# A change to a kernel

A Trainium2 kernel in Tile for eight cores. Each change is traced through the code before it is run; then its result is given, and at the end why.

## The inputs

From the reference program:

~~~python
D_MODEL = 2048
BATCH = 1
SEQ = 256
DEPTH = 1
RET_HEADS = 8
RET_DK = 128
RET_DV = 256
RET_CHUNK = 128
ROPE_BASE = 10000.0
MOBA_HEADS = 16
MOBA_HD = 128
MOBA_BLOCK = 256
MOBA_TOPK = 3
MOBA_Q_CHUNK = 64
D_FF = 5632
CONV_WIDTH = 3
NORM_EPS = 1e-6
GN_EPS = 1e-5
RET_QK_W = RET_HEADS * RET_DK
RET_V_W = RET_HEADS * RET_DV
MOBA_W = MOBA_HEADS * MOBA_HD
IN_SPLITS = (RET_QK_W, RET_QK_W, RET_V_W, RET_V_W, MOBA_W, MOBA_W, MOBA_W, D_MODEL, D_MODEL)
IN_WIDTH = sum(IN_SPLITS)
IN_OFFSETS = [int(o) for o in np.cumsum(IN_SPLITS)[:-1]]
kernel_name = "hybrid_retention_moba_convffn_block"
_drawn_inputs = setup_float32
def setup_float32(seed: int = 0) -> dict:
    key = jax.random.key(0)
    ks = jax.random.split(key, 18)
    f32 = jnp.float32
    L, D = DEPTH, D_MODEL
    def nrm(k, shape, scale):
        return jax.random.normal(k, shape, f32) * scale
    return {
        "x": nrm(ks[0], (BATCH, SEQ, D), 1.0),
        "c": nrm(ks[1], (BATCH, D), 1.0),
        "ada_w": nrm(ks[2], (L, D, 6 * D), 0.01),
        "ada_b": nrm(ks[3], (L, 6 * D), 0.01),
        "mix_norm_pre": 1.0 + nrm(ks[4], (L, D), 0.05),
        "mix_norm_post": 1.0 + nrm(ks[5], (L, D), 0.05),
        "w_in": nrm(ks[6], (L, D, IN_WIDTH), D ** -0.5),
        "ret_w_o": nrm(ks[7], (L, RET_V_W, D), RET_V_W ** -0.5),
        "moba_w_o": nrm(ks[8], (L, MOBA_W, D), MOBA_W ** -0.5),
        "w_out": nrm(ks[9], (L, D, D), D ** -0.5),
        "ffn_norm_pre": 1.0 + nrm(ks[10], (L, D), 0.05),
        "ffn_norm_post": 1.0 + nrm(ks[11], (L, D), 0.05),
        "ffn_w_up": nrm(ks[12], (L, D, 2 * D_FF), D ** -0.5),
        "ffn_conv_w": nrm(ks[13], (L, CONV_WIDTH, 2 * D_FF), CONV_WIDTH ** -0.5),
        "ffn_conv_b": nrm(ks[14], (L, 2 * D_FF), 0.01),
        "ffn_w_down": nrm(ks[15], (L, D_FF, D), D_FF ** -0.5),
    }
def setup_float32(seed=0):
    import zlib
    import numpy as np
    out = dict(_drawn_inputs(seed))
    spreads = {}
    factors = {'ffn_conv_b': 7.379}
    for name, (base, spread) in spreads.items():
        noise = np.random.default_rng([zlib.crc32(name.encode()), seed]).standard_normal(out[name].shape)
        drawn = base * np.exp(spread * noise) if base else spread * noise
        out[name] = __import__('jax').numpy.asarray(drawn.astype(out[name].dtype))
    for name, factor in factors.items():
        out[name] = (out[name] * factor).astype(out[name].dtype)
    return out
def setup_inputs():
    return {k: jnp.asarray(v).astype(jnp.bfloat16) for k, v in setup_float32(0).items()}
~~~

## The kernel

This version passes the check below.

~~~python
import ml_dtypes
import numpy as np
import concourse.bass as bass
from concourse import mybir
BF = mybir.dt.bfloat16
F32 = mybir.dt.float32
ACT = mybir.ActivationFunctionType
ALU = mybir.AluOpType
G = [list(range(8))]
D = 2048
def input_shard_spec():
    return {}
def _tables():
    bf = ml_dtypes.bfloat16
    t = {}
    t["ident"] = np.eye(128, dtype=np.float32).astype(bf)
    inv = 10000.0 ** (-np.arange(64, dtype=np.float64) / 64)
    ang = inv[:, None] * np.arange(256)[None, :]
    cos, sin = np.cos(ang), np.sin(ang)
    t["rope"] = np.stack(
        [np.concatenate([cos, cos], 0), np.concatenate([sin, -sin], 0)], 1
    ).astype(np.float32).astype(bf)
    h = np.arange(8)
    logg = np.log1p(-np.exp2(-5.0 - h))
    j = np.arange(128)[:, None]
    i = np.arange(256)[None, :]
    diff = i - j
    dec = np.where(diff[None] >= 0, np.exp(np.maximum(diff, 0)[None] * logg[:, None, None]), 0.0)
    t["dec"] = (dec * 128 ** -0.5).astype(np.float32).astype(bf)
    q = np.arange(128)[:, None]
    k = np.arange(128)[None, :]
    t["cmask"] = np.where(k <= q, 0.0, -1e30).astype(np.float32).astype(bf)
    t["e16"] = np.tile(np.eye(16, dtype=np.float32), (8, 1)).astype(bf)
    grp = np.tile(np.eye(16, dtype=np.float32), (8, 8)) / 2048
    t["grp"] = grp
    return t
def kernel(tc, ins, outs):
    nc = tc.nc
    out = outs[0]
    T = {n: nc.inline_tensor(a, name="tbl_" + n) for n, a in _tables().items()}
    pid = nc.sync.partition_id()
    pida = nc.scalar.partition_id()
    pidg = nc.gpsimd.partition_id()
    bulk = []
    depth = [4]
    def after(i, j):
        tc.add_manual_dep(
            i.ins, j.ins.name,
            mybir.DependencyInfo(mybir.DependencyClass.Sync, mybir.DependencyReason.DATA), reason="order")
    def in_order(i, j):
        tc.add_manual_dep(
            i.ins, j.ins.name,
            mybir.DependencyInfo(mybir.DependencyClass.NoSync, mybir.DependencyReason.DATA), reason="order")
    def bulk_load(dst, src):
        i = nc.sync.dma_start(out=dst, in_=src)
        if len(bulk) >= depth[0]:
            after(i, bulk[-depth[0]])
        bulk.append(i)
        return i
    def xchg(moves, stream, **kw):
        outs_ = [m[0] for m in moves]
        with tc.collective(replica_groups=G, shared_outs=outs_, sems=1, stream=stream) as cc:
            (recv,) = cc.sems
            inc = 0
            for dst, src, kind, pat in moves:
                inc += cc.remote_dma_broadcast_einops(dst, src, remote_sem=recv, **{kind: pat}, **kw)
            trig = cc.last_trigger
            cc.wait_inc(recv, inc, acquire=outs_)
        return trig
    with (
        tc.sbuf_pool(name="cst", bufs=1) as cst,
        tc.sbuf_pool(name="wp", bufs=1) as wp,
        tc.sbuf_pool(name="big", bufs=1) as big,
        tc.sbuf_pool(name="sm", bufs=1) as sm,
        tc.psum_pool(name="pp", bufs=8) as pp,
        tc.manual_schedule(engines={mybir.EngineType.PE, mybir.EngineType.SP}),
    ):
        def ps(shape, dt=F32, name="ps"):
            return pp.tile(shape, dt, name=name, tag="ps")
        _n = [0]
        def st(shape, dt=F32, bufs=2, tag=None):
            _n[0] += 1
            return sm.tile(shape, dt, name=f"{tag}_{_n[0]}", tag=tag, bufs=bufs)
        def r4(shape, name):
            return big.tile(shape, BF, name=name, tag="r4", bufs=5)
        def wtile(tag="w", shape=(128, 16, 256), bufs=8):
            _n[0] += 1
            return wp.tile(list(shape), BF, name=f"{tag}_{_n[0]}", tag=tag, bufs=bufs)
        def kview(w):
            return w[0].rearrange("(t p) c -> p t c", p=128)
        def load_w(w, col, n=256):
            t = wtile()
            v = kview(w)
            for s in range(0, 16, 4):
                bulk_load(t[:, s:s + 4, :], v[:, s:s + 4, bass.ds(pid * n + col, n)])
            return t
        PC = cst.tile([16, 128], BF, name="PC")
        nc.scalar.dma_start(out=PC[:], in_=ins["c"][0].rearrange("(a b) -> a b", b=128))
        ident = cst.tile([128, 128], BF, name="ident")
        nc.scalar.dma_start(out=ident[:], in_=T["ident"][:])
        P1 = cst.tile([40, 128], BF, name="P1")
        ab = ins["ada_b"][0].rearrange("(s r j b) -> s (r j) b", s=6, r=8, j=2)
        nc.gpsimd.dma_start(out=P1[16:20, :], in_=ab[0:2, bass.ds(pidg * 2, 2), :])
        nc.gpsimd.dma_start(out=P1[20:24, :], in_=ab[3:5, bass.ds(pidg * 2, 2), :])
        nc.gpsimd.dma_start(out=P1[24:40, :], in_=ins["ffn_norm_pre"][0].rearrange("(a b) -> a b", b=128))
        nc.gpsimd.dma_start(out=P1[0:16, :], in_=ins["mix_norm_pre"][0].rearrange("(a b) -> a b", b=128))
        nhalf = cst.tile([128, 1], F32, name="nhalf")
        nc.vector.memset(nhalf[:], -0.5)
        warm = cst.tile([128, 1], F32, name="warm")
        nc.scalar.activation(warm[:], nhalf[:], ACT.Tanh)
        xt = [r4([128, D], f"xt{i}") for i in range(2)]
        def load_x(i):
            for c0 in (0, 1024):
                bulk_load(xt[i][:, c0:c0 + 1024], ins["x"][0, 128 * i:128 * (i + 1), c0:c0 + 1024])
        load_x(0)
        load_x(1)
        w_sc1 = load_w(ins["ada_w"], 2048)
        w_sh1 = load_w(ins["ada_w"], 0)
        w_mq = load_w(ins["w_in"], 6144)
        n_gate = len(bulk)
        w_mk = load_w(ins["w_in"], 8192)
        w_mv = load_w(ins["w_in"], 10240)
        w_rqk = wtile()
        for c0 in (0, 128):
            for k0 in (0, 8):
                bulk_load(w_rqk[:, k0:k0 + 8, c0:c0 + 128],
                          kview(ins["w_in"])[:, k0:k0 + 8, bass.ds(pid * 128 + 8 * c0, 128)])
        w_rv = load_w(ins["w_in"], 2048)
        w_rg = load_w(ins["w_in"], 4096)
        w_ga = load_w(ins["w_in"], 12288)
        w_gb = load_w(ins["w_in"], 14336)
        w_mo = load_w(ins["moba_w_o"], 0)
        w_ro = load_w(ins["ret_w_o"], 0)
        w_out = wtile(shape=(128, 2, D))
        for j in range(2):
            for c0 in (0, 1024):
                bulk_load(w_out[:, j, c0:c0 + 1024],
                          ins["w_out"][0][bass.ds(pid * 256 + 128 * j, 128), c0:c0 + 1024])
        w_g1 = load_w(ins["ada_w"], 2 * 2048)
        w_sc2 = load_w(ins["ada_w"], 4 * 2048)
        w_sh2 = load_w(ins["ada_w"], 3 * 2048)
        n_up = len(bulk)
        vu = kview(ins["ffn_w_up"])
        def load_up(ab_, c0, n, k0, k1):
            _n[0] += 1
            t = wp.tile([128, k1 - k0, n], BF, name=f"wu_{_n[0]}", tag="w", bufs=8)
            step = 1024 // n
            for k in range(k0, k1, step):
                ke = min(k + step, k1)
                bulk_load(t[:, k - k0:ke - k0, :], vu[:, k:ke, bass.ds(pid * 704 + ab_ * 5632 + c0, n)])
            return t
        wu0 = [load_up(ab_, 0, 256, 0, 16) for ab_ in range(2)]
        wu1 = [[None, None], [None, None]]
        for ab_ in range(2):
            for kk, (k0, k1) in enumerate(((0, 9), (9, 16))):
                wu1[ab_][kk] = load_up(ab_, 256, 448, k0, k1)
        wd = wp.tile([128, 6, D], BF, name="wd")
        nc.vector.memset(wd[64:128, 5, :], 0.0)
        for t in range(5):
            for c0 in (0, 1024):
                bulk_load(wd[:, t, c0:c0 + 1024], ins["ffn_w_down"][0][bass.ds(pid * 704 + 128 * t, 128), c0:c0 + 1024])
        bulk_load(wd[0:64, 5, :], ins["ffn_w_down"][0][bass.ds(pid * 704 + 640, 64), :])
        w_g2 = load_w(ins["ada_w"], 5 * 2048)
        ones = cst.tile([128, 128], F32, name="ones")
        nc.vector.memset(ones[:], 1.0)
        ones16 = cst.tile([128, 16], BF, name="ones16")
        nc.vector.memset(ones16[:], 1.0)
        def rstd_of(ssq, n, eps):
            v = st([128, 1], tag="rv", bufs=4)
            nc.vector.tensor_scalar(v[:], ssq, 1.0 / n, eps, op0=ALU.mult, op1=ALU.add)
            r = st([128, 1], tag="rr", bufs=6)
            nc.gpsimd.tensor_tensor(r[:], v[:], nhalf[:], op=ALU.pow)
            return r
        pt = ps([128, 64], BF)
        nc.tensor.transpose(pt[:, 0:16], PC[:], ident[0:16, 0:16])
        ct = cst.tile([128, 16], F32, name="ct")
        nc.vector.tensor_copy(ct[:], pt[:, 0:16])
        cth = cst.tile([128, 16], F32, name="cth")
        nc.scalar.activation(cth[:], ct[:], ACT.Tanh, scale=0.5)
        csl = cst.tile([128, 16], F32, name="csl")
        nc.vector.scalar_tensor_tensor(csl[:], cth[:], 1.0, ct[:], op0=ALU.add, op1=ALU.mult)
        c16 = cst.tile([128, 16], BF, name="c16")
        nc.vector.tensor_scalar(c16[:], csl[:], 0.5, None, op0=ALU.mult)
        cpad = cst.tile([128, 16, 32], BF, name="cpad")
        nc.vector.memset(cpad[:], 0.0)
        nc.vector.tensor_scalar(cpad[:, :, 0], csl[:], 0.5, None, op0=ALU.mult)
        def ada_rows(w, eng):
            p = ps([128, 256])
            for k in range(16):
                jj = k % 4
                nc.tensor.matmul(p[32 * jj:32 * jj + 32, :], cpad[:, k, :], w[:, k, :],
                                 start=(k < 4), stop=(k >= 12), tile_position=(0, 32 * jj))
            r = st([128, 256], BF, tag="og", bufs=2)
            if eng == "v":
                nc.vector.tensor_copy(r[:], p[:])
            else:
                nc.scalar.copy(r[:], p[:])
            return r
        uT = big.tile([128, 16, 256], BF, name="uT", tag="u8", bufs=1)
        pxs = [ps([128, 4, 256], BF) for _ in range(4)]
        def x_hat(i):
            s4 = st([128, 4], tag="xss", bufs=2)
            xh = r4([128, D], f"xh{i}")
            for c in range(2):
                b = 1024 * c
                nc.scalar.activation(xh[:, b:b + 512], xt[i][:, b:b + 512], ACT.Square, accum_out=s4[:, 2 * c:2 * c + 1])
                nc.vector.scalar_tensor_tensor(
                    xh[:, b + 512:b + 1024], xt[i][:, b + 512:b + 1024], 1.0, xt[i][:, b + 512:b + 1024],
                    op0=ALU.mult, op1=ALU.mult, accum_out=s4[:, 2 * c + 1:2 * c + 2])
            ss = st([128, 1], tag="xs1", bufs=2)
            nc.vector.reduce_sum(ss[:], s4[:], axis=mybir.AxisListType.X)
            r = rstd_of(ss[:], D, 1e-6)
            for b in (0, 1024):
                nc.vector.tensor_scalar(xh[:, b:b + 1024], xt[i][:, b:b + 1024], r[:], None, op0=ALU.mult)
            for k in range(16):
                nc.tensor.transpose(pxs[k // 4][:, k % 4, 128 * i:128 * i + 128], xh[:, 128 * k:128 * k + 128], ident[:])
        pm = ps([128, 4])
        def ada_cols(w, o, k0, k1, pm=pm):
            for k in range(k0, k1):
                for j_ in range(2):
                    nc.tensor.matmul(pm[:, o + j_:o + j_ + 1], w[:, k, 128 * j_:128 * j_ + 128], c16[:, k:k + 1],
                                     start=(k + o + j_ == 0), stop=(k + o + j_ == 18))
        zw = cst.tile([128, 512], BF, name="zw")
        nc.vector.memset(zw[:], 0.0)
        def warm_pe(n):
            p = ps([128, 512])
            for _ in range(n):
                nc.tensor.matmul(p[:], zw[:, 0:128], zw[:], start=True, stop=True)
        warm_pe(11)
        x_hat(0)
        ada_cols(w_sc1, 0, 0, 8)
        x_hat(1)
        ada_cols(w_sc1, 0, 8, 16)
        nc.tensor.transpose(pt[:, 24:64], P1[:], ident[0:40, 0:40])
        p1t = cst.tile([128, 40], F32, name="p1t")
        nc.vector.tensor_copy(p1t[:], pt[:, 24:64])
        ada_cols(w_sh1, 2, 0, 8)
        ada_cols(w_sh1, 2, 8, 16)
        warm_pe(5)
        def cols_of(dst, r):
            for j_ in range(2):
                nc.tensor.matmul(dst[:, j_:j_ + 1], r[:, 128 * j_:128 * j_ + 128], ones[:, 0:1], start=True, stop=True)
        mod1 = cst.tile([128, 4], F32, name="mod1")
        nc.vector.tensor_tensor(mod1[:, 0:2], pm[:, 0:2], p1t[:, 18:20], op=ALU.add)
        m1 = nc.vector.tensor_tensor(mod1[:, 2:4], pm[:, 2:4], p1t[:, 16:18], op=ALU.add)
        after(bulk[n_gate - 1], m1)
        ev1 = cst.tile([128, 8, 4], F32, name="ev1")
        xchg([(ev1[:], mod1[:], "repeat", "R p f -> S p R f")], "m")
        a1 = cst.tile([128, 16], F32, name="a1")
        sh1 = cst.tile([128, 16], F32, name="sh1")
        nc.vector.scalar_tensor_tensor(
            a1[:].rearrange("p (r j) -> p r j", j=2), ev1[:, :, 0:2], 1.0,
            p1t[:, 0:16].rearrange("p (r j) -> p r j", j=2), op0=ALU.add, op1=ALU.mult)
        nc.vector.tensor_copy(sh1[:].rearrange("p (r j) -> p r j", j=2), ev1[:, :, 2:4])
        for k in range(16):
            src = pxs[k // 4][:, k % 4, :]
            if k % 5 in (1, 3):
                nc.scalar.activation(uT[:, k, :], src, ACT.Identity, scale=a1[:, k:k + 1], bias=sh1[:, k:k + 1])
            else:
                nc.vector.tensor_scalar(uT[:, k, :], src, a1[:, k:k + 1], sh1[:, k:k + 1], op0=ALU.mult, op1=ALU.add)
        def table_load(out, in_):
            after(nc.gpsimd.dma_start(out=out, in_=in_), m1)
        rope = cst.tile([128, 2, 256], BF, name="rope")
        table_load(out=rope[:], in_=T["rope"][:])
        cmask = cst.tile([128, 128], BF, name="cmask")
        table_load(out=cmask[:], in_=T["cmask"][:])
        dec = cst.tile([128, 256], BF, name="dec")
        table_load(out=dec[:], in_=T["dec"][bass.ds(pidg, 1), :, :].rearrange("o p f -> p (o f)"))
        e16 = cst.tile([128, 16], BF, name="e16")
        table_load(out=e16[:], in_=T["e16"][:])
        grp = cst.tile([128, 128], F32, name="grp")
        table_load(out=grp[:], in_=T["grp"][:])
        rowb = cst.tile([16, 4, 256], BF, name="rowb")
        for n_, (nm, off) in enumerate((
                ("ada_b", 2 * 2048), ("mix_norm_post", 0), ("ada_b", 5 * 2048), ("ffn_norm_post", 0))):
            table_load(
                out=rowb[:, n_, :],
                in_=ins[nm][0:1][:, bass.ds(pidg * 256 + off, 256)].to_broadcast([16, 256]))
        xs = []
        for h in range(2):
            t = cst.tile([128, 256], BF, name=f"xs{h}")
            table_load(
                out=t[:], in_=ins["x"][0][bass.ds(pidg * 16 + 128 * h, 16), :].rearrange("a (c f) -> c a f", c=8))
            xs.append(t)
        P2 = cst.tile([44, 128], BF, name="P2")
        for w in range(3):
            for h in range(2):
                r0 = (w * 2 + h) * 5
                table_load(
                    out=P2[r0:r0 + 5, :],
                    in_=ins["ffn_conv_w"][0, w][bass.ds(pidg * 704 + h * 5632, 640)].rearrange("(a b) -> a b", b=128))
                table_load(
                    out=P2[40 + w:41 + w, 64 * h:64 * h + 64],
                    in_=ins["ffn_conv_w"][0, w:w + 1][:, bass.ds(pidg * 704 + h * 5632 + 640, 64)])
        for h in range(2):
            table_load(
                out=P2[30 + 5 * h:35 + 5 * h, :],
                in_=ins["ffn_conv_b"][0][bass.ds(pidg * 704 + h * 5632, 640)].rearrange("(a b) -> a b", b=128))
            table_load(
                out=P2[43:44, 64 * h:64 * h + 64],
                in_=ins["ffn_conv_b"][0:1][:, bass.ds(pidg * 704 + h * 5632 + 640, 64)])
        sel = cst.tile([128, 2, 32], BF, name="sel")
        nc.gpsimd.memset(sel[:], 0.0)
        for c in range(2):
            nc.gpsimd.tensor_copy(sel[:, c, 16 * c:16 * c + 16], e16[:])
        def projT(w, c0):
            p = ps([128, 256])
            for k in range(16):
                nc.tensor.matmul(p[:], w[:, k, c0:c0 + 128], uT[:, k, :], start=(k == 0), stop=(k == 15))
            return p
        def projN(w, i):
            p = ps([128, 256])
            for k in range(16):
                nc.tensor.matmul(p[:], uT[:, k, 128 * i:128 * i + 128], w[:, k, :], start=(k == 0), stop=(k == 15))
            return p
        mqT = big.tile([128, 2, 256], BF, name="mqT")
        mkT = big.tile([128, 2, 256], BF, name="mkT")
        mv = big.tile([128, 2, 256], BF, name="mv")
        o_m = big.tile([128, 2, 256], BF, name="o_m")
        sc = 128 ** -0.5
        def moba_s(hh, qi):
            n = 128 * (qi + 1)
            s = ps([128, n])
            nc.tensor.matmul(s[:], mqT[:, hh, 128 * qi:128 * qi + 128], mkT[:, hh, 0:n], start=True, stop=False)
            nc.tensor.matmul(s[:, n - 128:n], ident[:], cmask[:], start=False, stop=True)
            mx = st([128, 1], tag="mx", bufs=2)
            nc.vector.reduce_max(mx[:], s[:], axis=mybir.AxisListType.X)
            nmx = st([128, 1], tag="nmx", bufs=2)
            nc.vector.tensor_scalar(nmx[:], mx[:], -sc, None, op0=ALU.mult)
            p = st([128, 256], BF, tag="pp", bufs=2)
            sm_ = st([128, 1], tag="psm", bufs=2)
            nc.scalar.activation(p[:, 0:n], s[:], ACT.Exp, scale=sc, bias=nmx[:], accum_out=sm_[:])
            ri = st([128, 1], tag="ri", bufs=2)
            nc.vector.reciprocal(ri[:], sm_[:])
            pn = st([128, 256], BF, tag="pn", bufs=4)
            nc.vector.tensor_scalar(pn[:, 0:n], p[:, 0:n], ri[:], None, op0=ALU.mult)
            return pn
        def moba_t(qi, pn):
            pT = ps([128, 2, 128], BF)
            for kb in range(qi + 1):
                nc.tensor.transpose(pT[:, kb, :], pn[:, 128 * kb:128 * kb + 128], ident[:])
            pTs = st([128, 2, 128], BF, tag="pTs", bufs=4)
            nc.scalar.copy(pTs[:, 0:qi + 1, :], pT[:, 0:qi + 1, :])
            return pTs
        def moba_o(hh, qi, pTs):
            o = ps([128, 128])
            for kb in range(qi + 1):
                nc.tensor.matmul(o[:], mv[:, kb, 128 * hh:128 * hh + 128], pTs[:, kb, :], start=(kb == 0), stop=(kb == qi))
            nc.scalar.copy(o_m[:, hh, 128 * qi:128 * qi + 128], o[:])
        def rope_of(p, dst):
            t1 = st([128, 256], tag="t256", bufs=10)
            t2 = st([128, 256], tag="t256", bufs=10)
            nc.vector.tensor_tensor(t1[:], p[:], rope[:, 0, :], op=ALU.mult)
            nc.vector.tensor_tensor(t2[0:64, :], p[64:128, :], rope[64:128, 1, :], op=ALU.mult)
            nc.vector.tensor_tensor(t2[64:128, :], p[0:64, :], rope[0:64, 1, :], op=ALU.mult)
            nc.vector.tensor_tensor(dst, t1[:], t2[:], op=ALU.add)
        rqT = big.tile([128, 256], BF, name="rqT")
        rkT = big.tile([128, 256], BF, name="rkT")
        rv = big.tile([128, 2, 256], BF, name="rv")
        rg = big.tile([128, 2, 256], BF, name="rg")
        pq = [ps([128, 256]) for _ in range(2)]
        for k in range(16):
            for hh in range(2):
                nc.tensor.matmul(pq[hh][:], w_mq[:, k, 128 * hh:128 * hh + 128], uT[:, k, :], start=(k == 0), stop=(k == 15))
        for hh in range(2):
            nc.scalar.copy(mqT[:, hh, :], pq[hh][:])
        for hh in range(2):
            nc.vector.tensor_copy(mkT[:, hh, :], projT(w_mk, 128 * hh)[:])
        nc.scalar.copy(mv[:, 0, :], projN(w_mv, 0)[:])
        pn = {}
        pn[0, 0] = moba_s(0, 0)
        pn[1, 0] = moba_s(1, 0)
        nc.scalar.copy(mv[:, 1, :], projN(w_mv, 1)[:])
        pn[0, 1] = moba_s(0, 1)
        pn[1, 1] = moba_s(1, 1)
        rope_of(projT(w_rqk, 0), rqT[:])
        pts = {}
        pts[0, 0] = moba_t(0, pn[0, 0])
        pts[1, 0] = moba_t(0, pn[1, 0])
        rope_of(projT(w_rqk, 128), rkT[:])
        pts[0, 1] = moba_t(1, pn[0, 1])
        pts[1, 1] = moba_t(1, pn[1, 1])
        moba_o(0, 0, pts[0, 0])
        moba_o(1, 0, pts[1, 0])
        nc.scalar.copy(rv[:, 0, :], projN(w_rv, 0)[:])
        moba_o(0, 1, pts[0, 1])
        moba_o(1, 1, pts[1, 1])
        om_all = big.tile([128, 8, 2, 256], BF, name="om_all")
        xchg([(om_all[:], o_m[:], "repeat", "R p j t -> S p R j t")], "m")
        nc.scalar.copy(rv[:, 1, :], projN(w_rv, 1)[:])
        sT0 = big.tile([128, 256], BF, name="sT0")
        sT1 = big.tile([128, 128], BF, name="sT1")
        p = ps([128, 256])
        nc.tensor.matmul(p[:], rkT[:, 0:128], rqT[:], start=True, stop=True)
        nc.vector.tensor_tensor(sT0[:], p[:], dec[:], op=ALU.mult)
        p = ps([128, 128])
        nc.tensor.matmul(p[:], rkT[:, 128:256], rqT[:, 128:256], start=True, stop=True)
        nc.vector.tensor_tensor(sT1[:], p[:], dec[:, 0:128], op=ALU.mult)
        for i in range(2):
            p = projN(w_rg, i)
            th = st([128, 256], tag="t256", bufs=10)
            nc.scalar.activation(th[:], p[:], ACT.Tanh, scale=0.5)
            nc.vector.scalar_tensor_tensor(rg[:, i, :], th[:], 1.0, p[:], op0=ALU.add, op1=ALU.mult)
        o_r = big.tile([128, 2, 256], BF, name="o_r")
        ogs = []
        for i in range(2):
            o = ps([128, 256])
            nc.tensor.matmul(o[:], sT0[:, 128 * i:128 * i + 128], rv[:, 0, :], start=True, stop=(i == 0))
            if i:
                nc.tensor.matmul(o[:], sT1[:], rv[:, 1, :], start=False, stop=True)
            bs = st([128, 6], tag="bs", bufs=2)
            nc.vector.bn_stats(bs[:], o[:])
            mv_ = st([128, 2], tag="mvv", bufs=2)
            nc.vector.bn_aggr(mv_[:], bs[:])
            r = rstd_of(mv_[:, 1:2], 1, 1e-5)
            rh = st([128, 1], tag="rh", bufs=2)
            nc.vector.tensor_scalar(rh[:], r[:], 0.5, None, op0=ALU.mult)
            oc = st([128, 256], tag="t256", bufs=10)
            nc.vector.tensor_scalar(oc[:], o[:], mv_[:, 0:1], rh[:], op0=ALU.subtract, op1=ALU.mult)
            og = st([128, 256], BF, tag="og", bufs=2)
            nc.vector.tensor_tensor(og[:], oc[:], rg[:, i, :], op=ALU.mult)
            ogs.append(og)
        sg = [big.tile([128, 2, 256], BF, name=nm) for nm in ("sa", "sb")]
        def gate_proj(q, j):
            p = projT((w_ga, w_gb)[q], 128 * j)
            th = st([128, 256], BF, tag="gth", bufs=2)
            nc.scalar.activation(th[:], p[:], ACT.Tanh, scale=0.5)
            nc.vector.tensor_scalar(sg[q][:, j, :], th[:], 0.5, 0.5, op0=ALU.mult, op1=ALU.add)
        gate_proj(0, 0)
        gate_proj(0, 1)
        for i in range(2):
            tp = ps([128, 2, 128], BF)
            for e in range(2):
                nc.tensor.transpose(tp[:, e, :], ogs[i][:, 128 * e:128 * e + 128], ident[:])
            nc.scalar.copy(o_r[:, :, 128 * i:128 * i + 128], tp[:])
        or_all = big.tile([128, 8, 2, 256], BF, name="or_all")
        xchg([(or_all[:], o_r[:], "repeat", "R p j t -> S p R j t")], "a")
        gate_proj(1, 0)
        gate_proj(1, 1)
        pt2 = ps([128, 44], BF)
        nc.tensor.transpose(pt2[:], P2[:], ident[0:44, 0:44])
        p2t = cst.tile([128, 44], F32, name="p2t")
        nc.vector.tensor_copy(p2t[:], pt2[:])
        cwb = cst.tile([128, 4, 11], F32, name="cwb")
        for w in range(4):
            src = p2t[:, 10 * w:10 + 10 * w]
            nc.vector.tensor_copy(cwb[:, w, 0:5], src[:, 0:5])
            nc.vector.tensor_scalar(cwb[:, w, 5:10], src[:, 5:10], 0.5, None, op0=ALU.mult)
            nc.vector.tensor_copy(cwb[0:64, w, 10:11], p2t[0:64, 40 + w:41 + w])
            nc.vector.tensor_scalar(cwb[64:128, w, 10:11], p2t[64:128, 40 + w:41 + w], 0.5, None, op0=ALU.mult)
        def grow(rows, dst, bi):
            p = ps([128, 256])
            nc.tensor.matmul(p[0:16, :], ones16[:], rows[:], start=True, stop=True)
            t = st([128, 256], tag="t256", bufs=10)
            nc.vector.scalar_tensor_tensor(t[0:16, :], p[0:16, :], 1.0, rowb[:, bi, :], op0=ALU.add, op1=ALU.add)
            return nc.vector.tensor_tensor(dst, t[0:16, :], rowb[:, bi + 1, :], op=ALU.mult)
        g1r = cst.tile([16, 256], F32, name="g1r")
        G1 = cst.tile([128, 256], F32, name="G1")
        g2r = cst.tile([16, 256], F32, name="g2r")
        G2 = cst.tile([128, 256], F32, name="G2")
        m2s = {}
        def mo(h, j):
            hs = slice(128 * h, 128 * h + 128)
            pm_ = ps([128, 128])
            for k in range(16):
                nc.tensor.matmul(pm_[:], w_mo[:, k, 128 * j:128 * j + 128], om_all[:, k // 2, k % 2, hs],
                                 start=(k == 0), stop=(k == 15))
            m2 = st([128, 128], tag="t128", bufs=8)
            nc.vector.tensor_tensor(m2[:], pm_[:], sg[1][:, j, hs], op=ALU.mult)
            m2s[h, j] = m2
        mg = [big.tile([128, 2, 128], BF, name=f"mg{h}") for h in range(2)]
        def ro(h, j, mid=None):
            hs = slice(128 * h, 128 * h + 128)
            pr = ps([128, 128])
            for k in range(16):
                nc.tensor.matmul(pr[:], w_ro[:, k, 128 * j:128 * j + 128], or_all[:, k // 2, k % 2, hs],
                                 start=(k == 0), stop=(k == 15))
                if k == 8 and mid:
                    mid()
            m1 = st([128, 128], tag="t128", bufs=8)
            nc.vector.tensor_tensor(m1[:], pr[:], sg[0][:, j, hs], op=ALU.mult)
            nc.vector.tensor_tensor(mg[h][:, j, :], m1[:], m2s[h, j][:], op=ALU.add)
        last_evac, last_trig = [None], [None]
        def rows_out(stat, wt, kn, nm, stream, mid=None, acts=(1, 3)):
            yp = r4([128, D], f"yp{nm}")
            for n_ in range(4):
                p = ps([128, 512])
                for k in range(kn):
                    nc.tensor.matmul(p[:], stat(k), wt[:, k, 512 * n_:512 * n_ + 512], start=(k == 0), stop=(k == kn - 1))
                    if mid and (n_, k) in mid:
                        mid[n_, k]()
                if n_ in acts:
                    e_ = nc.scalar.copy(yp[:, 512 * n_:512 * n_ + 512], p[:])
                else:
                    e_ = nc.vector.tensor_copy(yp[:, 512 * n_:512 * n_ + 512], p[:])
                last_evac[0] = e_
            rec = r4([128, D], f"rec{nm}")
            last_trig[0] = xchg([(rec[:], yp[:], "rearrange", "R (S a) f -> S (R a) f")], stream)
            return rec
        def sum_rows(rec, halves=False):
            y = ps([128, 256])
            order = [(0, 0), (0, 1), (1, 0), (1, 1), (0, 2), (0, 3), (1, 2), (1, 3)] if halves else [
                (e, q) for e in range(2) for q in range(4)]
            for e, q in order:
                c = 2 * q + e
                nc.tensor.matmul(y[32 * q:32 * q + 32, :], sel[:, e, :], rec[:, 256 * c:256 * c + 256],
                                 start=(e == 0), stop=(e == 1), tile_position=(0, 32 * q))
            return y
        def rstd_rows(y, dep=None, dve=None):
            scr = st([128, 256], BF, tag="scr3", bufs=4)
            sy = st([128, 1], tag="sy", bufs=2)
            nc.scalar.activation(scr[:], y[:], ACT.Square, accum_out=sy[:])
            pg = ps([128, 1])
            nc.tensor.matmul(pg[:], grp[:], sy[:], start=True, stop=True)
            v = st([128, 1], tag="rv", bufs=4)
            rv_ = nc.vector.tensor_scalar(v[:], pg[:], 1e-6, None, op0=ALU.add)
            if dve:
                in_order(rv_, dve)
            r = st([128, 1], tag="rr", bufs=6)
            pw = nc.gpsimd.tensor_tensor(r[:], v[:], nhalf[:], op=ALU.pow)
            if dep:
                in_order(pw, dep)
            return r
        zall = big.tile([128, 2, 8, 16, 16], BF, name="zall", tag="u8", bufs=1)
        x1r, ys = [None, None], [None, None]
        eps4 = cst.tile([128, 4], F32, name="eps4")
        nc.vector.memset(eps4[:], 0.0)
        nc.vector.memset(eps4[:, 0:1], 1e-6)
        nc.vector.memset(eps4[:, 3:4], 1e-6)
        xss = cst.tile([128, 2], F32, name="xss2")
        x1_op, g_op = {}, {}
        r2s = {}
        def resid0(dep=None):
            r = rstd_rows(ys[0], dep)
            g = st([128, 256], tag="t256", bufs=10)
            nc.vector.tensor_tensor(g[:], ys[0][:], G1[:], op=ALU.mult)
            x1_ = cst.tile([128, 256], F32, name="x1r0")
            x1_op[0] = nc.vector.scalar_tensor_tensor(x1_[:], g[:], r[:], xs[0][:], op0=ALU.mult, op1=ALU.add)
            x1r[0] = x1_
        def resid(h, dep=None, dve=None):
            y = ys[h]
            s4 = st([128, 4], tag="s4", bufs=2)
            scr = st([128, 256], BF, tag="scr3", bufs=4)
            nc.scalar.activation(scr[:], y[:], ACT.Square, accum_out=s4[:, 0:1])
            g = st([128, 256], tag="t256", bufs=10)
            g_op[h] = nc.vector.tensor_tensor(g[:], y[:], G1[:], op=ALU.mult)
            if dve:
                in_order(g_op[h], dve)
            scr = st([128, 256], BF, tag="scr3", bufs=4)
            nc.scalar.activation(scr[:], g[:], ACT.Square, accum_out=s4[:, 1:2])
            scr = st([128, 256], BF, tag="scr3", bufs=4)
            nc.vector.scalar_tensor_tensor(scr[:], g[:], 2.0, xs[h][:], op0=ALU.mult, op1=ALU.mult, accum_out=s4[:, 2:3])
            nc.vector.tensor_copy(s4[:, 3:4], xss[:, h:h + 1])
            pg = ps([128, 4])
            nc.tensor.matmul(pg[:], grp[:], s4[:], start=True, stop=True)
            v = st([128, 4], tag="v4", bufs=2)
            nc.vector.tensor_tensor(v[:], pg[:], eps4[:], op=ALU.add)
            r = st([128, 1], tag="rr", bufs=6)
            pw = nc.gpsimd.tensor_tensor(r[:], v[:, 0:1], nhalf[:], op=ALU.pow)
            if dep:
                in_order(pw, dep)
            t = st([128, 2], tag="v2", bufs=2)
            nc.vector.scalar_tensor_tensor(t[:, 0:1], v[:, 1:2], r[:], v[:, 2:3], op0=ALU.mult, op1=ALU.add)
            tv = nc.vector.scalar_tensor_tensor(t[:, 1:2], t[:, 0:1], r[:], v[:, 3:4], op0=ALU.mult, op1=ALU.add)
            r2 = st([128, 1], tag="rr", bufs=6)
            nc.gpsimd.tensor_tensor(r2[:], t[:, 1:2], nhalf[:], op=ALU.pow)
            r2s[h] = r2
            x1_ = cst.tile([128, 256], F32, name=f"x1r{h}")
            x1_op[h] = nc.vector.scalar_tensor_tensor(x1_[:], g[:], r[:], xs[h][:], op0=ALU.mult, op1=ALU.add)
            in_order(x1_op[h], tv)
            x1r[h] = x1_
        z_evac = {}
        def u2b(h):
            r2 = r2s[h]
            xn = st([128, 256], BF, tag="xn", bufs=2)
            nc.vector.tensor_scalar(xn[:], x1r[h][:], r2[:], None, op0=ALU.mult)
            tp = ps([128, 2, 128], BF)
            for j in range(2):
                nc.tensor.transpose(tp[:, j, :], xn[:, 128 * j:128 * j + 128], ident[:])
            z = st([128, 8, 2, 16], BF, tag="z", bufs=2)
            zt = st([128, 2, 8, 16], tag="t256", bufs=10)
            def per_feature(v):
                return v[:].rearrange("p (c j) -> p j c", j=2).unsqueeze(3).to_broadcast([128, 2, 8, 16])
            nc.vector.tensor_tensor(zt[:], tp[:].rearrange("p j (c a) -> p j c a", c=8), per_feature(a2), op=ALU.mult)
            z_evac[h] = nc.vector.tensor_tensor(z[:].rearrange("p c j a -> p j c a"), zt[:], per_feature(sh2), op=ALU.add)
            last_trig[0] = xchg([(zall[:, h].rearrange("p r k a -> p r (k a)"), z[:].rearrange("p c j a -> p (c j a)"),
                   "repeat", "R p f -> S p R f")], "ab"[h])
        rec1 = [None, None]
        mo(0, 0)
        mo(0, 1)
        ro(0, 0)
        ro(0, 1)
        mo(1, 0)
        rec1[0] = rows_out(lambda k: mg[0][:, k, :], w_out, 2, "w0", "a")
        after(bulk[n_up - 6], last_evac[0])
        for h in range(1, 2):
            scr = st([128, 256], BF, tag="scr3", bufs=4)
            in_order(nc.scalar.activation(scr[:], xs[h][:], ACT.Square, accum_out=xss[:, h:h + 1]), last_evac[0])
        mo(1, 1)
        r_g1 = ada_rows(w_g1, "v")
        def g1_out():
            after(bulk[n_up - 2], grow(r_g1, g1r[:], 0))
            xchg([(G1[:], g1r[:], "repeat", "R a f -> S (R a) f")], "m")
        ro(1, 0, g1_out)
        ys[0] = sum_rows(rec1[0])
        ro(1, 1, resid0)
        rec1[1] = rows_out(lambda k: mg[1][:, k, :], w_out, 2, "w1", "b", acts=(0, 1, 2))
        in_order(last_evac[0], x1_op[0])
        pm2 = ps([128, 4])
        warm_pe(2)
        r2s[0] = rstd_rows(x1r[0], last_trig[0])
        ada_cols(w_sc2, 0, 0, 16, pm2)
        ada_cols(w_sh2, 2, 0, 16, pm2)
        mod2 = cst.tile([128, 4], F32, name="mod2")
        nc.vector.tensor_tensor(mod2[:, 0:2], pm2[:, 0:2], p1t[:, 22:24], op=ALU.add)
        after(bulk[n_up + 2], nc.vector.tensor_tensor(mod2[:, 2:4], pm2[:, 2:4], p1t[:, 20:22], op=ALU.add))
        ev2 = cst.tile([128, 8, 4], F32, name="ev2")
        xchg([(ev2[:], mod2[:], "repeat", "R p f -> S p R f")], "m")
        a2 = cst.tile([128, 16], F32, name="a2")
        sh2 = cst.tile([128, 16], F32, name="sh2")
        nc.vector.scalar_tensor_tensor(
            a2[:].rearrange("p (r j) -> p r j", j=2), ev2[:, :, 0:2], 1.0,
            p1t[:, 24:40].rearrange("p (r j) -> p r j", j=2), op0=ALU.add, op1=ALU.mult)
        sh2_op = nc.vector.tensor_copy(sh2[:].rearrange("p (r j) -> p r j", j=2), ev2[:, :, 2:4])
        u2b(0)
        after(bulk[n_up + 4], z_evac[0])
        warm_pe(2)
        ys[1] = sum_rows(rec1[1])
        warm_pe(3)
        resid(1, last_trig[0], z_evac[0])
        warm_pe(4)
        gT = big.tile([128, 6, 256], BF, name="gT")
        nc.vector.memset(gT[64:128, 5, :], 0.0)
        hb = []
        for g in range(11):
            t = big.tile([128, 258], BF, name=f"hb{g}")
            nc.vector.memset(t[:, 0:2], 0.0)
            hb.append(t)
        def w_of(ab_, j, k):
            if j < 2:
                return wu0[ab_][:, k, 128 * j:128 * j + 128]
            kk, kr = (0, k) if k < 9 else (1, k - 9)
            n = 128 if j < 5 else 64
            return wu1[ab_][kk][:, kr, 128 * (j - 2):128 * (j - 2) + n]
        def up(g, t0, n, mid=None, k0=0, k1=16, p=None):
            if p is None:
                p = ps([128, n])
            for k in range(k0, k1):
                rhs = zall[:, t0 // 128, :, k, :] if n == 128 else zall[:, :, :, k, :]
                if k == 5 and mid:
                    mid()
                if g == 10:
                    for e in range(2):
                        nc.tensor.matmul(p[64 * e:64 * e + 64, :], w_of(e, 5, k), rhs,
                                         start=(k == 0), stop=(k == 15), tile_position=(0, 64 * e))
                else:
                    nc.tensor.matmul(p[:], w_of(g // 5, g % 5, k), rhs, start=(k == 0), stop=(k == 15))
            return p
        def conv(g, t0, n, p):
            o0 = 2 + t0
            nc.scalar.copy(hb[g][:, o0:o0 + n], p[:])
            c1 = st([128, 256], tag="t256", bufs=10)
            nc.scalar.activation(c1[:, 0:n], p[:], ACT.Identity, scale=cwb[:, 2, g:g + 1], bias=cwb[:, 3, g:g + 1])
            c2 = st([128, 256], tag="t256", bufs=10)
            nc.vector.scalar_tensor_tensor(c2[:, 0:n], hb[g][:, o0 - 1:o0 + n - 1], cwb[:, 1, g:g + 1], c1[:, 0:n],
                                           op0=ALU.mult, op1=ALU.add)
            c3 = st([128, 256], tag="c3", bufs=4)
            nc.vector.scalar_tensor_tensor(c3[:, 0:n], hb[g][:, o0 - 2:o0 + n - 2], cwb[:, 0, g:g + 1], c2[:, 0:n],
                                           op0=ALU.mult, op1=ALU.add)
            return c3
        gas = {}
        def up_a(j, t0, n, p=None):
            g = j if j < 5 else 10
            ca = conv(g, t0, n, up(g, t0, n) if p is None else p)
            m = 128 if j < 5 else 64
            th = st([128, 256], tag="t256", bufs=10)
            nc.scalar.activation(th[0:m, 0:n], ca[0:m, 0:n], ACT.Tanh, scale=0.5)
            g_ = st([128, 256], tag="fga", bufs=4)
            nc.vector.scalar_tensor_tensor(g_[0:m, 0:n], th[0:m, 0:n], 1.0, ca[0:m, 0:n], op0=ALU.add, op1=ALU.mult)
            gas[j, t0] = (g_, ca)
        def up_b(j, t0, n, p=None):
            g_, ca = gas[j, t0]
            if j < 5:
                cb_ = conv(5 + j, t0, n, up(5 + j, t0, n) if p is None else p)
                m = 128
            else:
                m = 64
                cb_ = st([128, 256], tag="t256", bufs=10)
                nc.scalar.copy(cb_[0:64, 0:n], ca[64:128, 0:n])
            nc.vector.tensor_tensor(gT[0:m, j, t0:t0 + n], g_[0:m, 0:n], cb_[0:m, 0:n], op=ALU.mult)
        p0 = up(0, 0, 128)
        p1 = up(1, 0, 128, lambda: u2b(1))
        after(bulk[n_up + 8], z_evac[1])
        up_a(0, 0, 128, p0)
        up_a(1, 0, 128, p1)
        up_b(0, 0, 128)
        up_b(1, 0, 128)
        up_a(0, 128, 128)
        up_a(1, 128, 128)
        up_b(0, 128, 128)
        up_b(1, 128, 128)
        for j in (2, 3, 4):
            up_a(j, 0, 256)
        p10 = up(10, 0, 256, k1=9)
        p7 = up(7, 0, 256, k1=9)
        up(10, 0, 256, k0=9, p=p10)
        up_a(5, 0, 256, p10)
        up_b(5, 0, 256)
        up_b(2, 0, 256, up(7, 0, 256, k0=9, p=p7))
        for j in (3, 4):
            up_b(j, 0, 256)
        yp2 = [r4([128, D], f"ypd{h}") for h in range(2)]
        rec2 = [r4([128, D], f"recd{h}") for h in range(2)]
        pd = {}
        def dn(h, n_, ks):
            if (h, n_) not in pd:
                pd[h, n_] = ps([128, 512])
            for k in ks:
                nc.tensor.matmul(pd[h, n_][:], gT[:, k, 128 * h:128 * h + 128], wd[:, k, 512 * n_:512 * n_ + 512],
                                 start=(k == 0), stop=(k == 4))
        def dn_evac(h, n_, eng):
            c0 = 512 * n_
            if eng == "av":
                nc.vector.tensor_copy(yp2[h][:, c0:c0 + 256], pd[h, n_][:, 0:256])
                nc.scalar.copy(yp2[h][:, c0 + 256:c0 + 512], pd[h, n_][:, 256:512])
            elif eng == "a":
                nc.scalar.copy(yp2[h][:, c0:c0 + 512], pd[h, n_][:])
            else:
                nc.vector.tensor_copy(yp2[h][:, c0:c0 + 512], pd[h, n_][:])
        def dn_send(h, c0, c1, stream):
            xchg([(rec2[h][:, c0:c1], yp2[h][:, c0:c1], "rearrange", "R (S a) f -> S (R a) f")], stream)
        fy = {}
        def fin_b(h, stream):
            y = fy[h]
            r = rstd_rows(y)
            g = st([128, 256], tag="t256", bufs=10)
            nc.vector.tensor_tensor(g[:], y[:], G2[:], op=ALU.mult)
            fin = st([128, 256], BF, tag="fin", bufs=2)
            nc.vector.scalar_tensor_tensor(fin[:], g[:], r[:], x1r[h][:], op0=ALU.mult, op1=ALU.add)
            fall = r4([128, D], f"fall{h}")
            xchg([(fall[:], fin[:], "repeat", "R (c a) f -> S (R a) (c f)")], stream, sizes={"c": 8})
            nc.sync.dma_start(out=out[0, 128 * h:128 * h + 128, :], in_=fall[:])
        KA = (0, 1, 2, 3, 5)
        dn(0, 0, KA)
        dn(0, 1, KA)
        dn(0, 0, (4,))
        dn_evac(0, 0, "v")
        dn(0, 1, (4,))
        dn_evac(0, 1, "a")
        dn(0, 2, KA + (4,))
        dn_evac(0, 2, "v")
        dn(0, 3, KA + (4,))
        dn_evac(0, 3, "av")
        dn_send(0, 0, 2048, "a")
        r_g2 = ada_rows(w_g2, "s")
        dn(1, 0, KA + (4,))
        dn_evac(1, 0, "a")
        grow(r_g2, g2r[:], 2)
        dn(1, 1, KA + (4,))
        dn_evac(1, 1, "v")
        xchg([(G2[:], g2r[:], "repeat", "R a f -> S (R a) f")], "m")
        dn_send(1, 0, 1024, "b")
        dn(1, 2, (0, 1))
        fy[0] = sum_rows(rec2[0])
        dn(1, 2, (2, 3, 5))
        fin_b(0, "m")
        dn(1, 2, (4,))
        dn_evac(1, 2, "a")
        dn(1, 3, KA + (4,))
        dn_evac(1, 3, "av")
        dn_send(1, 1024, 2048, "a")
        fy[1] = sum_rows(rec2[1], True)
        fin_b(1, "b")
~~~

## The check

Each version is built for the chip and then run in the instruction-level simulator with its race detector on. The run must end, and the outputs must be finite and agree with the reference within bounds. A version can fail by a data race, a semaphore race, a deadlock, NaN or inf, wrong values, a read of memory that it has not written, or a refusal by the build. The simulator fills memory that was never written with NaN and refuses most reads of bytes that still belong to an earlier tile. Tile gives a tile its slot at its first write; tiles of one tag take their slots in the order in which the code first writes them, while other ready work may be reordered; a deadlock over slots is found when the kernel is built.

## Change 1, to the kernel above

~~~diff
--- before.py
+++ after.py
@@ -2,6 +2,7 @@
 import numpy as np
 import concourse.bass as bass
 from concourse import mybir
+from concourse.libnrt import PhysicalAddress, get_dma_mask_from_physical, logical_to_physical_core_id
 BF = mybir.dt.bfloat16
 F32 = mybir.dt.float32
 ACT = mybir.ActivationFunctionType
@@ -712,24 +713,35 @@
         yp2 = [r4([128, D], f"ypd{h}") for h in range(2)]
         rec2 = [r4([128, D], f"recd{h}") for h in range(2)]
         pd = {}
-        def dn(h, n_, ks):
+        def dn(h, n_, ks, n=512):
             if (h, n_) not in pd:
-                pd[h, n_] = ps([128, 512])
+                pd[h, n_] = ps([128, n])
             for k in ks:
-                nc.tensor.matmul(pd[h, n_][:], gT[:, k, 128 * h:128 * h + 128], wd[:, k, 512 * n_:512 * n_ + 512],
+                nc.tensor.matmul(pd[h, n_][:], gT[:, k, 128 * h:128 * h + 128], wd[:, k, n * n_:n * n_ + n],
                                  start=(k == 0), stop=(k == 4))
         def dn_evac(h, n_, eng):
-            c0 = 512 * n_
-            if eng == "av":
-                nc.vector.tensor_copy(yp2[h][:, c0:c0 + 256], pd[h, n_][:, 0:256])
-                nc.scalar.copy(yp2[h][:, c0 + 256:c0 + 512], pd[h, n_][:, 256:512])
-            elif eng == "a":
-                nc.scalar.copy(yp2[h][:, c0:c0 + 512], pd[h, n_][:])
+            n = 512 if n_ < 4 else 256
+            if eng == "a":
+                nc.scalar.copy(yp2[h][:, n * n_:n * n_ + n], pd[h, n_][:])
             else:
-                nc.vector.tensor_copy(yp2[h][:, c0:c0 + 512], pd[h, n_][:])
+                nc.vector.tensor_copy(yp2[h][:, n * n_:n * n_ + n], pd[h, n_][:])
         def dn_send(h, c0, c1, stream):
             xchg([(rec2[h][:, c0:c1], yp2[h][:, c0:c1], "rearrange", "R (S a) f -> S (R a) f")], stream)
         fy = {}
+        fallD = [nc.dram_tensor(f"fall{h}", [128, D], BF) for h in range(2)]
+        def gather(dst, src, stream):
+            with tc.collective(replica_groups=G, shared_outs=[dst[:]], sems=1, stream=stream) as cc:
+                (recv,) = cc.sems
+                for arm in tc.SwitchCoreId([mybir.EngineType.Pool]):
+                    r = arm.logical % 8
+                    def phys(i):
+                        return logical_to_physical_core_id(arm.logical - r + i, arm.node_id_4)
+                    root = PhysicalAddress.from_phys(phys(0), node_id=arm.node_id_4)
+                    masks = [get_dma_mask_from_physical(phys(i), phys(0)) for i in range(8)]
+                    cc.remote_dma(dst[16 * r:16 * r + 16, :].rearrange("a (c f) -> c a f", c=8), src[:],
+                                  remote_sem=recv, pid=root.pnc, routing_id=root.rid, dma_engine_mask=masks[r])
+                    if r == 0:
+                        cc.wait_inc(recv, sum(bin(m).count("1") for m in masks), acquire=[dst[:]])
         def fin_b(h, stream):
             y = fy[h]
             r = rstd_rows(y)
@@ -737,10 +749,9 @@
             nc.vector.tensor_tensor(g[:], y[:], G2[:], op=ALU.mult)
             fin = st([128, 256], BF, tag="fin", bufs=2)
             nc.vector.scalar_tensor_tensor(fin[:], g[:], r[:], x1r[h][:], op0=ALU.mult, op1=ALU.add)
-            fall = r4([128, D], f"fall{h}")
-            xchg([(fall[:], fin[:], "repeat", "R (c a) f -> S (R a) (c f)")], stream, sizes={"c": 8})
-            nc.sync.dma_start(out=out[0, 128 * h:128 * h + 128, :], in_=fall[:])
-        KA = (0, 1, 2, 3, 5)
+            gather(fallD[h], fin, stream)
+            nc.sync.dma_start(out=out[0, 128 * h:128 * h + 128, :], in_=fallD[h][:])
+        KA = (0, 1, 5, 2, 3)
         dn(0, 0, KA)
         dn(0, 1, KA)
         dn(0, 0, (4,))
@@ -749,8 +760,9 @@
         dn_evac(0, 1, "a")
         dn(0, 2, KA + (4,))
         dn_evac(0, 2, "v")
-        dn(0, 3, KA + (4,))
-        dn_evac(0, 3, "av")
+        for n_ in (6, 7):
+            dn(0, n_, KA + (4,), 256)
+            dn_evac(0, n_, "va"[n_ - 6])
         dn_send(0, 0, 2048, "a")
         r_g2 = ada_rows(w_g2, "s")
         dn(1, 0, KA + (4,))
@@ -766,8 +778,9 @@
         fin_b(0, "m")
         dn(1, 2, (4,))
         dn_evac(1, 2, "a")
-        dn(1, 3, KA + (4,))
-        dn_evac(1, 3, "av")
+        for n_ in (6, 7):
+            dn(1, n_, KA + (4,), 256)
+            dn_evac(1, n_, "va"[n_ - 6])
         dn_send(1, 1024, 2048, "a")
         fy[1] = sum_rows(rec2[1], True)
         fin_b(1, "b")
~~~

### Trace

1. The diff, hunk by hunk.
 - Imports: three names from `concourse.libnrt`.
 - `dn`: a width `n=512`, which sizes the PSUM tile (tag "ps") and the `wd` column slice `n * n_:n * n_ + n`.
 - `dn_evac`: loses "av"; width is 512 for `n_ < 4`, else 256.
 - `fallD`: two DRAM tensors [128, 2048] in BF.
 - `gather`: one collective, one semaphore, an arm per core on Pool, a remote DMA to a root, and a wait in arm `r == 0`.
 - `fin_b`: drops the `fall` tile (tag "r4") and its broadcast; the output DMA reads `fallD[h]`.
 - `KA`: order becomes (0, 1, 5, 2, 3).
 - Calls: `dn(h, 3)` becomes `n_` 6 and 7 at width 256, evacuated by "v" and then "a".

2. Do the new indices cover the columns? For `n_ = 0, 1, 2` at 512 the slices are 0:512, 512:1024 and 1024:1536. For 6 at 256 the slice is 1536:1792, and for 7 it is 1792:2048. `wd` and `yp2` use the same numbers, because `dn_evac` derives 256 from `n_ >= 4`. Before `dn_send(0, 0, 2048, "a")`, all 2048 columns of `yp2[0]` are written. For h = 1, columns 0:1024 precede the first send, and 1024:1536, 1536:1792 and 1792:2048 precede the second. The dictionary keys (h, 6) and (h, 7) are new, so each gets its own tile.

3. Is accumulation intact? For `KA + (4,)` the sequence is 0, 1, 5, 2, 3, 4. `start=(k == 0)` is first and `stop=(k == 4)` is last. A [128, 256] F32 output is 1024 bytes per partition, inside a 2 KiB bank, and the two halves take separate slots. In `dn(0, 0, KA)` then `dn(0, 1, KA)`, both groups are open but in separate banks, so neither start clears the other's bits. `dn(1, 2, ...)` still runs 0, 1, then 2, 3, 5, then 4.

4. Is `gT[:, 5]` ready earlier? `up_b(5, 0, 256)` writes partitions 0:64 of slot 5, and `nc.vector.memset(gT[64:128, 5, :], 0.0)` writes the rest; `wd[64:128, 5, :]` is also zeroed. All are written in code before the first `dn`. `up_b(5)` precedes `up_b(2)`, so the new order waits for nothing later than before. Tile orders the read after its writers.

5. Could the PSUM slots deadlock? One more "ps" tile per half is requested. At the worst point `pd[1, 2]`, `fy[0]` and the `pg` of `fin_b(0)` live together with a few tiles awaiting evacuation. `pd[1, 2]` closes after `fin_b(0)` is traced, and its closing matmul needs only slot 4 of `gT`. `fy[0]` is held until G2 is ready. G2 comes from `grow(r_g2, ...)`, traced earlier on PE. After that come `pd[1, 6]`, `pd[1, 7]`, `fy[1]` and `pg`: with `pd[1, 2]`, `fy[0]` and the earlier `pg`, seven live tiles at most, within eight slots. No cycle appears.

6. Slots of "r4": two fewer tiles. `recd1` is now the last. Nothing new waits for a slot, and the removed `fall` wait on older r4 tiles goes with the tile. SBUF use does not grow.

7. Does the gather put data in the right place? The source `fin` has partition 16c + a: `sum_rows` gives chunk c = 2q + e to partitions 32q + 16e. The destination is rows 16r:16r+16, viewed as "a (c f) -> c a f" with c = 8, so its order is c, a, f = 8 × 16 × 256, equal to 128 × 256. Row 16r + a and column 256c + f match the old pattern "R (c a) f -> S (R a) (c f)". For r = 0 rows 0:16 are written, for r = 3 rows 48:64, and for r = 7 rows 112:128. They are disjoint and cover 128 rows. The 3-D against 2-D pairing is that of the `xs` loads, where `t[:]` receives "a (c f) -> c a f". SBUF to DRAM is a legal DMA direction; no PSUM is involved.

8. Does the semaphore count agree? Each sender i uses `masks[i]`, computed from `phys(i)` and `phys(0)`. The root waits for the sum of set bits over all eight masks. If each engine in a mask posts one increment, the total equals the wait, so no partial count passes. The Trainium skill's DMA page says an increment lands only after that engine's data, and that only the full count means all data landed. The exact count per remote DMA is in unprinted builder code, but the wait and senders use the same masks. Halves 0 and 1 open separate collectives, each with its own `recv`.

9. Who waits on cores 1 to 7? No arm but `r == 0` waits, and `recv` on those cores receives nothing, so nothing hangs there. On the root, `acquire=[dst[:]]` places the wait before the SP read of `fallD[h]`; Tile carries that dependency from Pool to SP. The source `fin` has two buffers for two halves, so it is never reused.

10. What do cores 1 to 7 read? `nc.sync.dma_start(out=out[...], in_=fallD[h][:])` is outside the switch and runs on every core. On cores 1 to 7 no line writes the local `fallD`, since every remote DMA goes to `pid=root.pnc`. Their copy therefore reads unwritten DRAM bytes, NaN in the simulator. No arithmetic uses those bytes: the copy is the last instruction to touch them. Whether that fails depends on which cores' outputs are compared, and no printed line says. The old kernel filled `out` on all eight cores; the new one deliberately forms the full result only on the root.

11. Weighing. PSUM, coverage, layout and count close. The riskiest access is the output DMA from `fallD`: on the root it is closed by `cc.wait_inc(recv, ..., acquire=[dst[:]])`; on the others it reads NaN. If every core's `out` is examined, NaN is certain; if the result is taken from the root, values are as before. The root-only form and the exact per-sender counts lean slightly to a root-only result, so a pass is forecast narrowly, with NaN in the output as the chief alternative.

Verdict before the run: it passes the check (chance of passing: 54 in 100).

### Result

The version produced NaN or inf.

~~~text
concourse.bass_interp.WorkerFailure: Worker process crashed during simulation: 2 (exit code 1), 3 (exit code 1), 4 (exit code 1), 5 (exit code 1), 6 (exit code 1), 7 (exit code 1)
Worker 2 raised bass_rust.NonfiniteError: fall0 has 262144 nan elements, 100%
(The other workers' errors are in this exception's `raised`, and on stderr.)
~~~

## Why change 1 failed

Another version passed the same check. Against the failing version:

~~~diff
--- before.py
+++ after.py
@@ -729,10 +729,10 @@
             xchg([(rec2[h][:, c0:c1], yp2[h][:, c0:c1], "rearrange", "R (S a) f -> S (R a) f")], stream)
         fy = {}
         fallD = [nc.dram_tensor(f"fall{h}", [128, D], BF) for h in range(2)]
-        def gather(dst, src, stream):
+        def gather(dst, src, stream, final):
             with tc.collective(replica_groups=G, shared_outs=[dst[:]], sems=1, stream=stream) as cc:
                 (recv,) = cc.sems
-                for arm in tc.SwitchCoreId([mybir.EngineType.Pool]):
+                for arm in tc.SwitchCoreId([mybir.EngineType.Pool, mybir.EngineType.SP]):
                     r = arm.logical % 8
                     def phys(i):
                         return logical_to_physical_core_id(arm.logical - r + i, arm.node_id_4)
@@ -742,6 +742,7 @@
                                   remote_sem=recv, pid=root.pnc, routing_id=root.rid, dma_engine_mask=masks[r])
                     if r == 0:
                         cc.wait_inc(recv, sum(bin(m).count("1") for m in masks), acquire=[dst[:]])
+                        nc.sync.dma_start(out=final, in_=dst[:])
         def fin_b(h, stream):
             y = fy[h]
             r = rstd_rows(y)
@@ -749,8 +750,7 @@
             nc.vector.tensor_tensor(g[:], y[:], G2[:], op=ALU.mult)
             fin = st([128, 256], BF, tag="fin", bufs=2)
             nc.vector.scalar_tensor_tensor(fin[:], g[:], r[:], x1r[h][:], op0=ALU.mult, op1=ALU.add)
-            gather(fallD[h], fin, stream)
-            nc.sync.dma_start(out=out[0, 128 * h:128 * h + 128, :], in_=fallD[h][:])
+            gather(fallD[h], fin, stream, out[0, 128 * h:128 * h + 128, :])
         KA = (0, 1, 5, 2, 3)
         dn(0, 0, KA)
         dn(0, 1, KA)
~~~

In `gather` every sender's `cc.remote_dma` targets `pid=root.pnc`, so the rows land only in the root's `fallD[h]`. No line writes the local `fallD[h]` on the other arms. Yet `nc.sync.dma_start(out=out[0, 128 * h:128 * h + 128, :], in_=fallD[h][:])` stands after the switch, so every core runs it.

`cc.wait_inc` executes nothing. It makes this core's later accesses to `dst` wait for a count, and the join pads the other arms up to the root's total. A non-root core's read is therefore released with no data behind it, and it does not hang.

Non-root cores read a never-written tensor: 128 × 2048 = 262144 elements, exactly the message's "262144 nan elements, 100%". The check's rule against non-finite values and unwritten reads decides the case. The message names workers 2 to 7.

The repair removes that line from `fin_b`, puts `nc.sync.dma_start(out=final, in_=dst[:])` under `if r == 0`, and adds SP to `SwitchCoreId`. It cures the stray read, and the passing check shows that the other cores' `out` is not needed.

On a chip only the checker objects: stale bytes would reach an unused `out` while the root's copy is right (not run).

The trace in hindsight. Step 10 reached the fault: "no line writes the local `fallD`" on cores 1 to 7, and the copy "is outside the switch and runs on every core". It then made the verdict hang on "which cores' outputs are compared". That was the wrong question. The check as printed fails a version for NaN or inf and for a read of memory that it has not written, and the copy is such a read on every non-root core, whoever compares the result. Step 11 let the root-only design outweigh this.

Step 9 is also loose. "Tile carries that dependency from Pool to SP" is false: `cc.wait_inc` executes nothing on Pool, and the later read itself waits for the count. "Nothing hangs there" holds because the join pads the other arms' counts, a reason the step lacks.

The columns, accumulation order, row layout and slot counts of steps 2 to 7 recount correctly.

To carry over. When a broadcast to all cores becomes a send to one root, check that every later read of the destination is confined to the root's arm, because a read after the join runs on cores whose copy nobody wrote.
